# A change to a kernel

A Trainium2 kernel in Tile. Each change is traced through the code before it is run; then its result is given, and at the end why.

## The inputs

From the reference program:

~~~python
D_MODEL = 1024
BATCH = 1
SEQ = 512
DEPTH = 2
GRID_W = 64
CTX_LEN = 256
D_CONV = 512
CONV_K = 31
D_SSD = 512
SSD_HEADDIM = 64
SSD_HEADS = D_SSD // SSD_HEADDIM
SSD_GROUPS = 2
SSD_STATE = 128
SSD_CONV_K = 5
SSD_CHUNK = 128
D_BC = SSD_GROUPS * SSD_STATE
D_XBC = D_SSD + 2 * D_BC
D_MIX = D_CONV + D_SSD
D_IN = 2 * D_CONV + D_SSD + D_XBC + 2 * SSD_HEADS
MOE_GROUPS = 4
MOE_PER_GROUP = 4
N_EXPERTS = MOE_GROUPS * MOE_PER_GROUP
MOE_TOPK = 2
EXPERT_FF = 256
RMS_EPS = 1e-6
LN_EPS = 1e-5
kernel_name = "hymba_conformer_ssd_hmoe_prefix_dit"
_drawn_inputs = setup_inputs
def setup_inputs(seed: int = 0) -> dict:
    key = jax.random.key(seed)
    ks = iter(jax.random.split(key, 40))
    f32 = jnp.float32
    def nrm(shape, scale):
        return scale * jax.random.normal(next(ks), shape, f32)
    def gain(shape):
        return 1.0 + nrm(shape, 0.02)
    dt0 = jnp.exp(jax.random.uniform(next(ks), (DEPTH, 2, SSD_HEADS), f32,
                                     math.log(1e-3), math.log(1e-1)))
    return {
        "x": nrm((BATCH, SEQ, D_MODEL), 1.0),
        "c": nrm((BATCH, D_MODEL), 1.0),
        "ctx": nrm((BATCH, CTX_LEN, D_MODEL), 1.0),
        "c_ctx": nrm((D_MODEL,), 1.0),
        "w_ada": nrm((DEPTH, D_MODEL, 6 * D_MODEL), 0.5 * D_MODEL ** -0.5),
        "b_ada": nrm((DEPTH, 6 * D_MODEL), 0.02),
        "g_mix": gain((DEPTH, D_MODEL)),
        "g_ffn": gain((DEPTH, D_MODEL)),
        "w_in": nrm((DEPTH, D_MODEL, D_IN), D_MODEL ** -0.5),
        "conv_w": nrm((DEPTH, CONV_K, D_CONV), CONV_K ** -0.5),
        "conv_b": nrm((DEPTH, D_CONV), 0.02),
        "conv_ln_g": gain((DEPTH, D_CONV)),
        "conv_ln_b": nrm((DEPTH, D_CONV), 0.02),
        "ssd_conv_w": nrm((DEPTH, SSD_CONV_K, D_XBC), SSD_CONV_K ** -0.5),
        "ssd_conv_b": nrm((DEPTH, D_XBC), 0.02),
        "dt_bias": dt0 + jnp.log(-jnp.expm1(-dt0)),
        "a_log": jnp.log(jax.random.uniform(next(ks), (DEPTH, 2, SSD_HEADS), f32, 1.0, 16.0)),
        "d_skip": gain((DEPTH, SSD_HEADS)),
        "ssd_norm_g": gain((DEPTH, D_SSD)),
        "w_out": nrm((DEPTH, D_MIX, D_MODEL), D_MIX ** -0.5),
        "w_router_group": nrm((DEPTH, D_MODEL, MOE_GROUPS), D_MODEL ** -0.5),
        "b_router_group": nrm((DEPTH, MOE_GROUPS), 0.01),
        "w_router_expert": nrm((DEPTH, D_MODEL, N_EXPERTS), D_MODEL ** -0.5),
        "b_router_expert": nrm((DEPTH, N_EXPERTS), 0.01),
        "w_gate": nrm((DEPTH, N_EXPERTS, D_MODEL, EXPERT_FF), D_MODEL ** -0.5),
        "w_up": nrm((DEPTH, N_EXPERTS, D_MODEL, EXPERT_FF), D_MODEL ** -0.5),
        "w_down": nrm((DEPTH, N_EXPERTS, EXPERT_FF, D_MODEL), EXPERT_FF ** -0.5),
        "g_final": gain((D_MODEL,)),
    }
def setup_inputs(seed=0):
    import zlib
    import numpy as np
    out = dict(_drawn_inputs(seed))
    spreads = {}
    factors = {'ctx': 3.786,
     'c_ctx': 3.158,
     'g_mix': 3.989,
     'g_ffn': 3.431,
     'conv_b': 4.487,
     'conv_ln_g': 7.657,
     'conv_ln_b': 6.524,
     'ssd_conv_b': 4.738,
     'd_skip': 64.0,
     'ssd_norm_g': 6.37,
     'b_router_group': 8.0,
     'b_router_expert': 8.0,
     'g_final': 9.855}
    for name, (base, spread) in spreads.items():
        noise = np.random.default_rng([zlib.crc32(name.encode()), seed]).standard_normal(out[name].shape)
        drawn = base * np.exp(spread * noise) if base else spread * noise
        out[name] = jnp.asarray(drawn.astype(out[name].dtype))
    for name, factor in factors.items():
        out[name] = (out[name] * factor).astype(out[name].dtype)
    return out
~~~

## The kernel

This version passes the check below. Parts that the changes do not touch are left out, as marked.

~~~python
from contextlib import ExitStack
import concourse.bass as bass
import concourse.tile as tile
from concourse import mybir
from concourse.bass import ds
from concourse._compat import with_exitstack
F32 = mybir.dt.float32
F32R = mybir.dt.float32r
BF = mybir.dt.bfloat16
I32 = mybir.dt.int32
AF = mybir.ActivationFunctionType
OP = mybir.AluOpType
AX = mybir.AxisListType
PSUM = bass.MemoryType.PSUM
DRAM = bass.MemoryType.DRAM
P = 128
D = 1024
NL, NX = 512, 256
NT = NL + NX
K8 = 8
NE = 16
NH = 8
RMS_EPS = 1e-6
LN_EPS = 1e-5
EXTRA = (5, 1)
MAXOV = (11, 7)
def bcast(src, offset, ap):
    return bass.AP(tensor=src.tensor, offset=src.offset + offset, ap=ap)
@with_exitstack
def hybrid_kernel(ctx: ExitStack, tc: tile.TileContext, x, c, ctxt, c_ctx, w_ada, b_ada, g_mix, g_ffn,
# ... lines 31 to 35 left out
    V, G, S, T = nc.vector, nc.gpsimd, nc.scalar, nc.tensor
    const = ctx.enter_context(tc.tile_pool(name="const", bufs=1))
    main = ctx.enter_context(tc.tile_pool(name="main", bufs=1))
    sml = ctx.enter_context(tc.tile_pool(name="sml", bufs=2))
    psum = ctx.enter_context(tc.tile_pool(name="psum", bufs=2, space=PSUM))
    dram = ctx.enter_context(tc.tile_pool(name="dram", bufs=1, space=DRAM))
    def mm_tile():
        return psum.tile([P, 1024], F32, name="mm")
    def tp_tile():
        return psum.tile([P, 512], F32, name="tp")
    def sm_tile():
        return psum.tile([P, 512], F32, name="sm")
    def chunk(src, i):
        return src[i * P:(i + 1) * P, :].rearrange("p (s f) -> p s f", s=2)
    def halves(t):
        return t.rearrange("p (s f) -> p s f", s=2)
    def load_x():
        t = main.tile([P, 2, 6, 512], F32, name="bigA")
        for src, c0, c1 in ((x, 0, 4), (ctxt, 4, 6)):
            for h in range(2):
                nc.sync.dma_start(out=t[:, h, c0:c1, :],
                                  in_=src[0].rearrange("(c p) (s f) -> s p c f", p=P, s=2)[h])
        return t
    start_stack = ExitStack()
    startp = start_stack.enter_context(tc.tile_pool(name="startp", bufs=1))
    crow = startp.tile([16, P], F32, name="crow")
    nc.sync.dma_start(out=crow[0:8, :], in_=c[0].rearrange("(k p) -> k p", p=P))
    nc.sync.dma_start(out=crow[8:16, :], in_=c_ctx.rearrange("(k p) -> k p", p=P))
    X = load_x()
    ones = const.tile([P, P], F32, name="ones")
    V.memset(ones, 1.0)
    inv512 = const.tile([P, P], F32, name="inv512")
    V.memset(inv512, 1.0 / 512.0)
    def tri(name, pat, cm, op, dt=F32):
        t = const.tile([P, P], dt, name=name)
        G.affine_select(out=t, in_=ones, pattern=[[pat, P]], compare_op=op, fill=0.0, base=0,
                        channel_multiplier=cm)
        return t
    ident = tri("ident", 1, -1, OP.is_equal)
    LE = tri("LE", 1, -1, OP.is_ge)
    GE = tri("GE", -1, 1, OP.is_ge)
    GT = tri("GT", -1, 1, OP.is_gt)
    LT = tri("LT", 1, -1, OP.is_gt)
    LTb = const.tile([P, P], BF, name="LTb")
    V.tensor_copy(LTb, LT)
    onesb = const.tile([P, P], BF, name="onesb")
    V.memset(onesb, 1.0)
    sel8 = const.tile([P, 4, 2], F32, name="sel8")
    G.affine_select(out=sel8, in_=ones[:, 0:8].rearrange("p (j s) -> p j s", s=2),
                    pattern=[[-32, 4], [-1, 2]], compare_op=OP.is_equal, fill=0.0, base=0,
                    channel_multiplier=1)
    selsum = const.tile([P, 20], F32, name="selsum")
    tmp4 = startp.tile([P, 4, 20], F32, name="tmp4")
    G.affine_select(out=tmp4, in_=ones[:, 0:80].rearrange("p (j s) -> p j s", s=20),
                    pattern=[[-32, 4], [-1, 20]], compare_op=OP.is_equal, fill=0.0, base=0,
                    channel_multiplier=1)
    V.tensor_reduce(selsum, tmp4.rearrange("p j s -> p s j"), axis=AX.X, op=OP.add)
    iota128 = const.tile([P, P], F32, name="iota128")
    G.iota(iota128, pattern=[[1, P]], base=0, channel_multiplier=0, allow_small_or_imprecise_dtypes=True)
    tokid = const.tile([P, 6], F32, name="tokid")
    G.iota(tokid, pattern=[[P, 6]], base=0, channel_multiplier=1, allow_small_or_imprecise_dtypes=True)
    base16 = const.tile([P, 16], F32, name="base16")
    G.iota(base16, pattern=[[P, 16]], base=0, channel_multiplier=0, allow_small_or_imprecise_dtypes=True)
    zrow = const.tile([P, 8], F32, name="zrow")
    V.memset(zrow, 0.0)
    mhalf = const.tile([P, 8], F32, name="mhalf")
    V.memset(mhalf, -0.5)
    def columns(rows, n, name, pool=const):
        ps = sm_tile()
        T.transpose(ps[:, :n], rows, ident[:n, :n])
        t = pool.tile([P, n], F32, name=name)
        V.tensor_copy(t, ps[:, :n])
        return t
    ccol = columns(crow, 16, "ccol", startp)
    csil = startp.tile([P, 16], F32, name="csil")
    S.activation(csil, ccol, AF.Silu)
    cstat = const.tile([P, K8, 16, 2], F32, name="cstat")
    V.tensor_copy(cstat, csil.rearrange("p (s k) -> p k s", s=2)[:, :, None, :].to_broadcast([P, K8, 16, 2]))
    start_stack.close()
    dtb = const.tile([P, 2, 16], F32, name="dtb")
    alog = const.tile([P, 2, 16], F32, name="alog")
    dsk = const.tile([P, 2, 8], F32, name="dsk")
    rb = const.tile([P, 2, 20], F32, name="rb")
    wr = const.tile([P, 2, K8, 32], F32, name="wr")
    pcol = const.tile([P, 120], F32, name="pcol")
    cwcol = [const.tile([P, 124], F32, name=f"cwcol{l}") for l in range(2)]
    av = const.tile([P, 2, 16], F32, name="av")
    def params():
        prow = main.tile([120, P], F32, name="t4", bufs=8)
# ... lines 125 to 127 left out
        cwrow = main.tile([124, 2, P], F32, name="t4", bufs=8)
# ... lines 129 to 148 left out
    def ada_steps(l, t):
        bt = main.tile([P, 512], F32, name="ad", bufs=3)
        nc.sync.dma_start(out=bt, in_=bcast(b_ada, l * 6144 + t * 2048, [[512, 4], [0, 32], [1, 512]]))
        gm = None
        if t != 1:
            gm = main.tile([P, 512], F32, name="ad", bufs=3)
# ... lines 155 to 159 left out
        ps = sm_tile()
        for k in range(K8):
            w = main.tile([P, 2048], F32, name="wraw", bufs=3)
# ... lines 163 to 172 left out
        if t == 0:
            ps = sm_tile()
            for cc in range(4):
                T.matmul(ps[:, cc * 8:cc * 8 + 8], sb[:, cc * P:(cc + 1) * P],
                         sel8.rearrange("p j s -> p (j s)"), start=True, stop=True)
            at = const.tile([P, 4, 4, 2], F32, name=f"adaT{l}")
            V.tensor_copy(at.rearrange("p c j s -> p (c j s)"), ps[:, 0:32])
            adaT[l] = at
        else:
            ad = dram.tile([P, 512], F32, name=f"ada{l}{t}")
# ... lines 183 to 186 left out
    def ada_fill(n):
        while n and queue:
            if next(queue[0], "end") == "end":
                queue.pop(0)
            else:
                n -= 1
    def shift1(l, k, s):
        return adaT[l][:, k % 4, k // 4, s:s + 1]
    def gain1(l, k, s):
        return adaT[l][:, k % 4, 2 + k // 4, s:s + 1]
    def row_bcast(l, *which, tile=None):
        r = main.tile([P, 2, 2, 512], F32, name="wraw", bufs=3) if tile is None else tile
        for i, (t, jj, s) in enumerate(which):
            nc.sync.dma_start(out=r[:, i], in_=bcast(adad[l, t], (64 * jj + s) * 512,
                                                     [[0, P], [32 * 512, 2], [1, 512]]))
        return [r[:, i] for i in range(len(which))]
    def rstd_of(ss, n, width, eps):
        ms = sml.tile([P, 8], F32, name="ms")
        V.tensor_scalar(ms[:, :n], ss[:, :n], 1.0 / width, eps, op0=OP.mult, op1=OP.add)
        r = sml.tile([P, 8], F32, name="rstd")
        G.tensor_tensor(r[:, :n], ms[:, :n], mhalf[:, :n], op=OP.pow)
        return r
    streams = ((0, 4, 0, NL, 0), (4, 6, NL, NT, 1))
    def sumsq(src, ss, i):
        junk = main.tile([P, D], F32, name="t4", bufs=8)
        S.activation(halves(junk), src, AF.Square, accum_out=ss[:, i:i + 1])
    def quarters():
        return [main.tile([P, 4, NT], F32R, name="Hq", bufs=4) for _ in range(4)]
    def modulate(src, n, hi, lo, scale, bias, mode):
        t = main.tile([P, 512], F32, name="t4", bufs=8)
        if mode == 0:
            V.tensor_scalar(t[:, :n], src, scale, bias, op0=OP.mult, op1=OP.add)
        else:
            S.activation(t[:, :n], src, AF.Identity, scale=scale, bias=bias)
        S.copy(hi, t[:, :n])
        (G if mode == 2 else V).tensor_sub(lo, t[:, :n], hi)
    def xcol(X, i, k):
        return X[:, k // 4, i, (k % 4) * P:(k % 4 + 1) * P]
    def norm_in(l, X, begin):
        ss = sml.tile([P, 8], F32, name="ss")
        for c0, c1, t0, t1, s in streams:
            for i in range(c0, c1):
                sumsq(X[:, :, i, :], ss, i)
            r = rstd_of(ss[:, c0:c1], c1 - c0, D, RMS_EPS)
            for i in range(c0, c1):
                V.tensor_scalar(X[:, :, i, :], X[:, :, i, :], r[:, i - c0:i - c0 + 1], None, op0=OP.mult)
        raw = None
        if l == 0:
            st = ExitStack()
            raw = st.enter_context(tc.tile_pool(name="rawp", bufs=1)).tile([P, K8, NT], F32, name="raw")
            for c0, c1, t0, t1, s in streams:
                for k in range(K8):
                    ps = tp_tile()
                    for i in range(c0, c1):
                        T.transpose(ps[:, (i - c0) * P:(i - c0 + 1) * P], xcol(X, i, k), ident)
                    (S.copy if k % 2 else V.tensor_copy)(raw[:, k, t0:t1], ps[:, :t1 - t0])
            for _ in ada_steps(0, 0):
# ... lines 244 to 250 left out
        for c0, c1, t0, t1, s in streams if l else ((0, 0, 0, NT, 0),):
            for k in range(K8):
                for d0, d1, s in ((t0, t1, s),) if l else ((0, NL, 0), (NL, NT, 1)):
                    n = d1 - d0
                    if raw is None:
                        src = tp_tile()[:, :n]
                        for i in range(c0, c1):
                            T.transpose(src[:, (i - c0) * P:(i - c0 + 1) * P], xcol(X, i, k), ident)
                        mode = k % 2
                    else:
# ... lines 261 to 267 left out
    def load_w(src, c0, n, extra=None):
# ... lines 269 to 271 left out
        for k0 in range(0, K8, kper):
            t = main.tile([P, kper, w], F32, name="wp", bufs=2)
# ... lines 274 to 280 left out
    def split_w(raw, eng):
        parts = []
        kper = K8 // len(raw)
        for t in raw:
            hi = main.tile([P, kper, t.shape[2]], F32R, name="t4", bufs=8)
            lo = main.tile([P, kper, t.shape[2]], F32R, name="t4", bufs=8)
            S.copy(hi, t)
            eng.tensor_sub(lo, t, hi)
            parts.append((hi, lo))
        return [(lambda k, a, b, q=q: parts[k // kper][q][:, k % kper, a:b]) for q in range(2)]
    def weights(reqs, eng):
        raw = [load_w(*reqs[0])]
        nxt = None
        for i in range(len(reqs)):
            cur = nxt if nxt is not None else split_w(raw.pop(0), eng)
            nxt = None
            if i + 1 < len(reqs):
                raw.append(load_w(*reqs[i + 1]))
                nxt = split_w(raw.pop(0), eng)
            yield cur
    def mm3(dst, k, lh, ll, rh, rl):
        T.matmul(dst, lh, rh, start=(k == 0), stop=False)
        T.matmul(dst, lh, rl, start=False, stop=False)
        T.matmul(dst, ll, rh, start=False, stop=(k == K8 - 1))
    for l in range(2):
# ... lines 306 to 324 left out
        mixp = mix_stack.enter_context(tc.tile_pool(name=f"mix{l}", bufs=1))
        xz = main.tile([P, 2, 6, 512], F32, name="bigA")
        xs, zs = xz[:, 0], xz[:, 1]
        BT = mixp.tile([P, 2, NT], F32, name="BT")
        CT = mixp.tile([P, 2, NT], F32, name="CT")
        def vtile():
            t = mixp.tile([P, 4, NT], F32, name="v")
            return [t[:, i] for i in range(4)]
        vt = vtile()
        def proj_T(wh, wl, full):
            ps = mm_tile()
            for k in range(K8):
                for t0, t1 in ((0, NL), (NL, NT))[:2 if full else 1]:
                    mm3(ps[:, t0:t1], k, wh(k, 0, P), wl(k, 0, P),
                        hh(k, t0, t1), hl(k, t0, t1))
            return ps
        ng = NL if last else NT
        for i in range(4):
            wh, wl = first.pop() if first else next(stream)
            ps = proj_T(wh, wl, not last)
            S.activation(vt[i][:, :ng], ps[:, :ng], AF.Sigmoid)
# ... lines 346 to 350 left out
        dtr = mixp.tile([P, 2, 6, 8], F32, name="dtr")
        def z_chunk(half, i, wh, wl):
            n = 272 if half == 0 else 256
            only_dt = last and i >= 4
            if only_dt and half == 1:
                return
            a = 256 if only_dt else 0
# ... lines 358 to 371 left out
        dts = mixp.tile([P, 2, 6, 8], F32, name="dts")
        dA = mixp.tile([P, 2, 6, 8], F32, name="dA")
        f96 = lambda t: t.rearrange("p d c h -> p (d c h)")
        u = sml.tile([P, 96], F32, name="sp_u")
        den = sml.tile([P, 96], F32, name="sp_d")
        V.tensor_scalar(den, f96(dtr), -1.0, None, op0=OP.mult)
        V.tensor_tensor(den, den, f96(dtr), op=OP.min)
        S.activation(u, den, AF.Exp)
        V.tensor_scalar(den, u, 2.0, None, op0=OP.add)
        V.reciprocal(den, den)
        V.tensor_mul(u, u, den)
        s2 = sml.tile([P, 96], F32, name="sp_s")
        V.tensor_mul(s2, u, u)
        hn = sml.tile([P, 96], F32, name="sp_h")
        V.tensor_scalar(hn, s2, 2.0 / 17.0, 2.0 / 15.0, op0=OP.mult, op1=OP.add)
        for d in (13, 11, 9, 7, 5, 3, 1):
            V.tensor_mul(hn, hn, s2)
            V.tensor_scalar(hn, hn, 2.0 / d, None, op0=OP.add)
        V.tensor_mul(hn, hn, u)
        V.scalar_tensor_tensor(f96(dts), f96(dtr), 0.0, hn, op0=OP.max, op1=OP.add)
        V.tensor_mul(dA, dts, av[:, l].rearrange("p (d h) -> p d h", d=2)[:, :, None, :].to_broadcast([P, 2, 6, 8]))
        ps = sm_tile()
        dAf, dAb = dA[:, 0].rearrange("p c h -> p (c h)"), dA[:, 1].rearrange("p c h -> p (c h)")
        for a, b, m, r in ((0, 48, LE, dAf), (48, 96, GE, dAb), (96, 144, GT, dAf), (144, 192, LT, dAb),
                           (192, 288, ones, f96(dA))):
            T.matmul(ps[:, a:b], m, r, start=True, stop=True)
        ex = mixp.tile([P, 3, 2, 6, 8], F32, name="ex")
        S.activation(ex.rearrange("p q d c h -> p (q d c h)"), ps[:, :288], AF.Exp)
        V.tensor_mul(ex[:, 1], ex[:, 1], dts)
        cum = mixp.tile([P, 2, 6, 8], F32, name="cum")
        V.tensor_copy(f96(cum), ps[:, 0:96])
        pt = tp_tile()
        T.transpose(pt[0:96, 0:P], f96(cum), ident)
        cumT = main.tile([P, 512], F32, name="ad", bufs=3)
        V.tensor_copy(cumT[0:96, 0:P], pt[0:96, 0:P])
        cumd = dram.tile([96, P], F32, name=f"cumd{l}")
        nc.sync.dma_start(out=cumd, in_=cumT[0:96, 0:P])
        def t2_tile():
            return mixp.tile([P, 512], F32, name="t2", bufs=2)
        def hbc(t, d, c, n):
            return t[:, d, c, :, None].to_broadcast([P, NH, n])
        def hview(t):
            return t.rearrange("p (h q) -> p h q", h=NH)
        def xbc_tile(ct):
            wh, wl = next(stream)
            full = not (last and ct >= 6)
            ps = proj_T(wh, wl, full)
            xpt = main.tile([P, 776], F32, name="t4", bufs=8)
            for a, b in ((0, 2), (514, 518), (774, 776)):
                G.memset(xpt[:, a:b], 0.0)
            S.copy(xpt[:, 2:514], ps[:, 0:512])
            n = 512
            if full:
                S.copy(xpt[:, 518:774], ps[:, 512:768])
                n = 772
            xa = main.tile([P, 772], F32, name="t4", bufs=8)
            for tap in range(5):
                col = pcol[:, 40 + (l * 5 + tap) * 8 + ct:41 + (l * 5 + tap) * 8 + ct]
                if tap == 0:
                    V.tensor_scalar(xa[:, :n], xpt[:, 0:n], col, None, op0=OP.mult)
                else:
                    V.scalar_tensor_tensor(xa[:, :n], xpt[:, tap:tap + n], col, xa[:, :n],
                                           op0=OP.mult, op1=OP.add)
            bcol = pcol[:, 24 + l * 8 + ct:25 + l * 8 + ct]
            segs = ((0, 512, 0), (512, 768, 516))[:2 if full else 1]
            for t0, t1, a0 in segs:
                if ct < 4:
                    dst = xa[:, a0:a0 + t1 - t0]
                elif ct < 6:
                    dst = BT[:, ct - 4, t0:t1]
                else:
                    dst = CT[:, ct - 6, t0:t1]
                S.activation(dst, xa[:, a0:a0 + t1 - t0], AF.Silu, bias=bcol)
                if ct < 4:
                    pt = tp_tile()
                    nch = (t1 - t0) // P
                    for q in range(nch):
                        T.transpose(pt[:, q * P:(q + 1) * P], dst[:, q * P:(q + 1) * P], ident)
                    c0 = t0 // P
                    S.copy(xs[:, c0:c0 + nch, ct * P:(ct + 1) * P],
                           pt[:, :nch * P].rearrange("p (c f) -> p c f", f=P))
        for ct in cts[:6]:
            xbc_tile(ct)
            ada_fill(1 + ct % 2)
        def rest():
            for ct in cts[6:]:
                xbc_tile(ct)
                yield
            wh, wl = next(stream)
            for i in range(6):
                z_chunk(1, i, wh, wl)
                if i % 2:
                    yield
        ada_fill(99)
        left = rest()
        def fill(n):
            for _ in range(n):
                next(left, None)
        def tapc(k, ct):
            return cwcol[l][:, k * 4 + ct:k * 4 + ct + 1]
        acc = mixp.tile([P, 4, NT], F32, name="acc")
        def conv_lat(ct, eng):
            src, dst = vt[ct], acc[:, ct]
            eng.tensor_scalar(dst[:, :NL], src[:, :NL], tapc(15, ct), None, op0=OP.mult)
            s3 = src[:, :NL].rearrange("p (r w) -> p r w", w=64)
            d3 = dst[:, :NL].rearrange("p (r w) -> p r w", w=64)
            for k in range(31):
# ... lines 479 to 484 left out
                else:
# ... lines 486 to 488 left out
                    da, sa = dst[:, b0 * 64:b1 * 64], src[:, (b0 + o) * 64:(b1 + o) * 64]
                eng.scalar_tensor_tensor(da, sa, tapc(k, ct), da, op0=OP.mult, op1=OP.add)
        def conv_ctx(ct, eng):
            src, dst = vt[ct], acc[:, ct]
            eng.tensor_scalar(dst[:, NL:NT], src[:, NL:NT], tapc(15, ct), None, op0=OP.mult)
            for k in range(31):
                o = k - 15
                if o == 0:
                    continue
                a0, a1 = NL + max(0, -o), NT - max(0, o)
                eng.scalar_tensor_tensor(dst[:, a0:a1], src[:, a0 + o:a1 + o], tapc(k, ct), dst[:, a0:a1],
                                         op0=OP.mult, op1=OP.add)
        for ct in range(4):
            conv_lat(ct, V)
            if not last:
                conv_ctx(ct, V)
        def ln_steps():
# ... lines 506 to 513 left out
            for t0, t1 in ((0, NL), (NL, NT))[:1 if last else 2]:
                T.matmul(pm[:, t0:t1], inv512, sq[:, t0:t1], start=True, stop=True)
            V.tensor_tensor(acc[:, :, :ng], acc[:, :, :ng], pm[:, None, :ng].to_broadcast([P, 4, ng]), op=OP.subtract)
            sq2 = vtile()
            for ct in range(4):
                S.activation(sq2[ct][:, :ng], acc[:, ct, :ng], AF.Square)
            for ct in (1, 2, 3):
                G.tensor_add(sq2[0][:, :ng], sq2[0][:, :ng], sq2[ct][:, :ng])
            yield
            n = ng // P
            ps = sm_tile()
            for i in range(n):
                T.matmul(ps[:, i:i + 1], sq2[0][:, i * P:(i + 1) * P], ones[:, 0:1], start=True, stop=True)
            r = rstd_of(ps, n, 512.0, LN_EPS)
            yield
            pr = mm_tile()
            for i in range(n):
                T.matmul(pr[:, i * P:(i + 1) * P], r[:, i:i + 1].to_broadcast([P, P]), ident, start=True, stop=True)
            V.tensor_mul(acc[:, :, :ng], acc[:, :, :ng], pr[:, None, :ng].to_broadcast([P, 4, ng]))
            for ct in range(4):
                S.activation(acc[:, ct, :ng], acc[:, ct, :ng], AF.Silu, scale=pcol[:, 8 + 4 * l + ct:9 + 4 * l + ct],
                             bias=pcol[:, 16 + 4 * l + ct:17 + 4 * l + ct])
            yield
        ln = ln_steps()
# ... lines 538 to 540 left out
        sng = main.tile([P, 512], F32, name="ad", bufs=3)
        nc.sync.dma_start(out=sng, in_=bcast(ssd_norm_g, l * 512, [[0, P], [1, 512]]))
        Sa, Sb, Sc = [main.tile([P, 4, 512], F32, name="wraw", bufs=3) for _ in range(3)]
        St = {4: [Sa[:, 0], Sa[:, 1]], 5: [Sa[:, 2], Sa[:, 3]], 1: [Sb[:, 0], Sb[:, 1]],
              2: [Sb[:, 2], Sb[:, 3]], 0: [Sc[:, 0], None], 3: [None, Sc[:, 1]]}
        v4 = lambda t: t.rearrange("p d (h q) -> p d h q", h=NH)
        both = lambda t, c, n: t[:, :, c, :, None].to_broadcast([P, 2, NH, n])
        for c in (4, 5, 0, 3, 1, 2):
            xw = main.tile([P, 2, 512], F32, name="t4", bufs=8)
            G.tensor_mul(v4(xw), hview(xs[:, c, :])[:, None].to_broadcast([P, 2, NH, 64]), both(ex[:, 1], c, 64))
            pt = tp_tile()
            for g in range(2):
                T.transpose(pt[:, g * P:(g + 1) * P], BT[:, g, c * P:(c + 1) * P], ident)
            Bt = t2_tile()
            V.tensor_copy(Bt[:, :256], pt[:, :256])
            for d in range(2):
                if St[c][d] is None:
                    continue
                ps = sm_tile()
                for g in range(2):
                    T.matmul(ps[:, g * 256:(g + 1) * 256], Bt[:, g * P:(g + 1) * P],
                             xw[:, d, g * 256:(g + 1) * 256], start=True, stop=True)
                S.copy(St[c][d], ps)
        fill(1)
        chain = ((4, 5, 0, 1, 2), (5, 4, 3, 2, 1))
        for i in range(1, 5):
            for d in range(2):
                c0, c1 = chain[d][i - 1], chain[d][i]
                t = mixp.tile([P, 512], F32, name="Y", bufs=3)
                V.tensor_mul(hview(t), hview(St[c0][d]), hbc(ex[:, 2], d, c1, 64))
                (G if d else V).tensor_add(St[c1][d], St[c1][d], t)
        ln_fill()
        fill(1)
        ln_fill()
        prev = ({5: 4, 0: 5, 1: 0, 2: 1, 3: 2}, {4: 5, 3: 4, 2: 3, 1: 2, 0: 1})
        def prep(c):
            for d in range(2):
                e = E[c % 2][d]
                nc.sync.dma_start(out=e.rearrange("p h q -> p (h q)"),
                                  in_=bcast(cumd, (d * 48 + c * 8) * P, [[0, P], [1, NH * P]]))
                for h in range(NH):
                    S.activation(e[:, h, :], e[:, h, :], AF.Relu, scale=-1.0, bias=cum[:, d, c, h:h + 1])
                S.activation(e, e, AF.Exp, scale=-1.0)
                G.affine_select(out=e, in_=e, pattern=[[0, NH], [(1, -1)[d], P]],
                                compare_op=OP.is_ge, fill=0.0, base=0, channel_multiplier=(-1, 1)[d])
        def fin(c):
            dirs = [d for d in range(2) if c in prev[d]]
            pf = mm_tile()
            for d in dirs:
                H = St[prev[d][c]][d]
                for g in range(2):
                    T.matmul(pf[:, d * 512 + g * 256:d * 512 + (g + 1) * 256], CT[:, g, c * P:(c + 1) * P],
                             H[:, g * 256:(g + 1) * 256], start=True, stop=True)
            Y = mixp.tile([P, 512], F32, name="Y", bufs=3)
            G.tensor_mul(hview(Y), hview(xs[:, c, :]), dsk[:, l, :, None].to_broadcast([P, NH, 64]))
            for i, d in enumerate(dirs):
                t = t2_tile()
                V.tensor_mul(hview(t), hview(pf[:, d * 512:(d + 1) * 512]), hbc(ex[:, 0], d, c, 64))
                (V if i else G).tensor_add(Y, Y, t)
            pq = sm_tile()
            for g in range(2):
                T.matmul(pq[:, g * P:(g + 1) * P], BT[:, g, c * P:(c + 1) * P], CT[:, g, c * P:(c + 1) * P],
                         start=True, stop=True)
            for d in range(2):
                e = E[c % 2][d].rearrange("p (g h) q -> p g h q", g=2)
                V.tensor_mul(e, e, pq[:, :256].rearrange("p (g q) -> p g q", g=2)[:, :, None, :].to_broadcast([P, 2, 4, P]))
            G.tensor_mul(v4(xdt), hview(xs[:, c, :])[:, None].to_broadcast([P, 2, NH, 64]), both(dts, c, 64))
            pyT = sm_tile()
            for h in range(0, NH, 2):
                for d in range(2):
                    for j in range(2):
                        T.matmul(pyT[64 * j:64 * j + 64, h * 64:h * 64 + P], xdt[:, d, (h + j) * 64:(h + j + 1) * 64],
                                 E[c % 2][d][:, h + j, :], start=(d == 0), stop=(d == 1))
            yT = t2_tile()
            S.copy(yT, pyT)
            py = tp_tile()
            for f in range(4):
                T.transpose(py[:, f * P:(f + 1) * P], yT[:, f * P:(f + 1) * P], ident)
            V.tensor_add(Y, Y, py)
            V.tensor_mul(Y, Y, zs[:, c, :])
            junk = E[c % 2][0][:, 0:4].rearrange("p h q -> p (h q)")
            ss = sml.tile([P, 8], F32, name="ss")
            S.activation(junk, Y, AF.Square, accum_out=ss[:, 0:1])
            r = rstd_of(ss, 1, 512.0, RMS_EPS)
            V.scalar_tensor_tensor(Y, Y, r[:, 0:1], sng, op0=OP.mult, op1=OP.mult)
            pt = tp_tile()
            for f in range(4):
                T.transpose(pt[:, f * P:(f + 1) * P], Y[:, f * P:(f + 1) * P], ident)
            p3 = pt.rearrange("p (f t) -> p f t", f=4)
            S.copy(mss[0][:, :, c * P:(c + 1) * P], p3)
            V.tensor_sub(mss[1][:, :, c * P:(c + 1) * P], p3, mss[0][:, :, c * P:(c + 1) * P])
        fill(99)
        for _ in ln:
            pass
        mss = [main.tile([P, 4, NT], F32R, name="Hq", bufs=4) for _ in range(2)]
        mcv = [main.tile([P, 4, NT], F32R, name="Hq", bufs=4) for _ in range(2)]
        mh = lambda k, a, b: (mcv, mss)[k // 4][0][:, k % 4, a:b]
        ml = lambda k, a, b: (mcv, mss)[k // 4][1][:, k % 4, a:b]
        act_streams = streams[:1 if last else 2]
        load_wo = lambda n4: load_w(w_out[l], 256 * n4, 256)
        def residual(i):
            src = (chunk(xsave, i) if last else chunk(x[0], i)) if i < 4 else chunk(ctxt[0], i - 4)
            nc.sync.dma_start(out=X1[:, :, i, :], in_=src)
        def out_proj(n4, w, i0):
            wh, wl = w
            cs = slice(256 * (n4 % 2), 256 * (n4 % 2) + 256)
            ps = mm_tile()[:, 0:512]
            for i in range(i0, i0 + 2):
                d = ps[:, (i - i0) * 256:(i - i0 + 1) * 256]
                for k in range(K8):
                    mm3(d, k, mh(k, i * P, (i + 1) * P), ml(k, i * P, (i + 1) * P), wh(k, 0, 256), wl(k, 0, 256))
            t = main.tile([P, 2, 256], F32, name="ad", bufs=3)
            V.tensor_mul(t, ps.rearrange("p (c f) -> p c f", c=2),
                         rows[i0 // 4][:, n4 // 2, None, cs].to_broadcast([P, 2, 256]))
            xc = X1[:, n4 // 2, i0:i0 + 2, cs]
            V.tensor_add(xc, xc, t)
        X1 = xz
        order = tuple(range(ng // P))
        K3 = mixp.tile([P, 3, NH, P], F32, name="v")
        E = ((K3[:, 0], K3[:, 1]), (K3[:, 2], Sc[:, 2:4].rearrange("p a (h q) -> p (a h) q", q=P)))
        def split_conv(cts):
            for ct in cts:
                S.copy(mcv[0][:, ct, :ng], acc[:, ct, :ng])
                (V if ct % 2 else G).tensor_sub(mcv[1][:, ct, :ng], acc[:, ct, :ng], mcv[0][:, ct, :ng])
        prep(0)
        split_conv(range(4))
        acc2 = mixp.tile([P, 3, 2, 512], F32, name="acc")
        xdt = acc2[:, 0]
        rows = row_bcast(l, *[(1, 0, st[4]) for st in act_streams], tile=acc2[:, 1:3])
        ws = {}
        for c in order:
            if c < order[-1]:
                prep(c + 1)
            fin(c)
            residual(c)
            if c < 2:
                ws[c] = split_w(load_wo(c), (V, G)[c])
            if c % 2:
                for n4 in range(2):
                    out_proj(n4, ws[n4], c - 1)
        for n4 in range(2, 4):
            ws[n4] = split_w(load_wo(n4), G)
        for n4 in range(2, 4):
            for i0 in order[::2]:
                out_proj(n4, ws[n4], i0)
        mix_stack.close()
        moe_stack = ExitStack()
        moep = moe_stack.enter_context(tc.tile_pool(name=f"moe{l}", bufs=1))
        nchk = 4 if last else 6
        ntok = nchk * P
        E_x, M_x = EXTRA[l], MAXOV[l]
        nblk = NE + M_x
        nst = (NE + E_x) * P
        h2d = dram.tile([ntok, D], F32, name=f"h2d{l}")
        ysl = dram.tile([nst + 1, D], F32, name=f"ysl{l}")
        nc.sync.dma_start(out=ysl[nst:nst + 1, :].rearrange("o (p k) -> (o p) k", p=P), in_=zrow)
        h2q = [main.tile([P, 4, NT], F32, name="Hq", bufs=4) for _ in range(2)]
        for c0, c1, t0, t1, s in act_streams:
            gr, sr = row_bcast(l, (2, 0, s), (1, 1, s))
            for i in range(c0, c1):
                ss = sml.tile([P, 8], F32, name="ss")
                sumsq(X1[:, :, i, :], ss, 0)
                r = rstd_of(ss, 1, D, RMS_EPS)
                h2 = main.tile([P, D], F32, name="t4", bufs=8)
                V.scalar_tensor_tensor(halves(h2), X1[:, :, i, :], r[:, 0:1], gr, op0=OP.mult, op1=OP.mult)
                V.tensor_add(halves(h2), halves(h2), sr)
                nc.scalar.dma_start(out=h2d[i * P:(i + 1) * P, :], in_=h2)
                for h in range(2):
                    pt = tp_tile()
                    for k in range(4):
                        T.transpose(pt[:, k * P:(k + 1) * P], h2[:, (4 * h + k) * P:(4 * h + k + 1) * P], ident)
                    S.copy(h2q[h][:, :, i * P:(i + 1) * P], pt.rearrange("p (k t) -> p k t", k=4))
        pl = mm_tile()
        for kk in range(2):
# ... lines 715 to 718 left out
        lp = main.tile([P, NT], F32, name="t4", bufs=8)
        V.tensor_copy(lp[:, :ntok], pl[:, :ntok])
        pg = sm_tile()
        for i in range(nchk):
            T.matmul(pg[:, i * 20:(i + 1) * 20], lp[:, i * P:(i + 1) * P], selsum, start=True, stop=True)
        def rt(name, *shape, dt=F32):
            return moep.tile([P, *shape], dt, name=name)
        C = nchk
        lg = rt("lg", C, 20)
        V.tensor_add(lg, pg[:, :C * 20].rearrange("p (c e) -> p c e", c=C), rb[:, l, None, :].to_broadcast([P, C, 20]))
        L4, L16 = lg[:, :, 0:4], lg[:, :, 4:20]
        def bc4(t, n=4):
            return t[:, :, None].to_broadcast([P, C, n])
        def first_onehot(vals, mx, name):
            eq = rt(name + "e", C, 4)
            V.tensor_tensor(eq, vals, bc4(mx), op=OP.is_equal)
            for j in range(1, 4):
                V.tensor_max(eq[:, :, j], eq[:, :, j], eq[:, :, j - 1])
            oh = rt(name, C, 4)
            V.tensor_copy(oh[:, :, 0], eq[:, :, 0])
            V.tensor_sub(oh[:, :, 1:4], eq[:, :, 1:4], eq[:, :, 0:3])
            return oh
        gmax = rt("gmax", C)
        V.tensor_reduce(gmax, L4, axis=AX.X, op=OP.max)
        ge = rt("ge", C, 4)
        V.tensor_sub(ge, L4, bc4(gmax))
        S.activation(ge, ge, AF.Exp)
        gprob = rt("gprob", C)
        V.tensor_reduce(gprob, ge, axis=AX.X, op=OP.add)
        V.reciprocal(gprob, gprob)
        ohg = first_onehot(L4, gmax, "ohg")
        el16 = rt("el16", C, 4, 4)
        V.tensor_mul(el16, L16.rearrange("p c (g e) -> p c g e", g=4), ohg[:, :, :, None].to_broadcast([P, C, 4, 4]))
        el = rt("el", C, 4)
        V.tensor_reduce(el, el16.rearrange("p c g e -> p c e g"), axis=AX.X, op=OP.add)
        emax = rt("emax", C)
        V.tensor_reduce(emax, el, axis=AX.X, op=OP.max)
        V.tensor_sub(el, el, bc4(emax))
        S.activation(el, el, AF.Exp)
        v1 = rt("v1", C)
        V.tensor_reduce(v1, el, axis=AX.X, op=OP.max)
        oh1 = first_onehot(el, v1, "oh1")
        el2 = rt("el2", C, 4)
        V.scalar_tensor_tensor(el2, oh1, -2.0, el, op0=OP.mult, op1=OP.add)
        v2 = rt("v2", C)
        V.tensor_reduce(v2, el2, axis=AX.X, op=OP.max)
# ... lines 765 to 772 left out
        OH = rt("OH", 2, C, 16)
        for q, o in enumerate((oh1, oh2)):
            V.tensor_mul(OH[:, q].rearrange("p c (g e) -> p c g e", g=4), ohg[:, :, :, None].to_broadcast([P, C, 4, 4]),
                         o[:, :, None, :].to_broadcast([P, C, 4, 4]))
        OHs = rt("OHs", C, 16, dt=BF)
        V.tensor_add(OHs, OH[:, 0], OH[:, 1])
        pk = sm_tile()
        T.matmul(pk[:, :C * 16], LTb, OHs.rearrange("p c e -> p (c e)"), start=True, stop=True)
        T.matmul(pk[:, 256:256 + C * 16], onesb, OHs.rearrange("p c e -> p (c e)"), start=True, stop=True)
        tot = pk[:, 256:256 + C * 16].rearrange("p (c e) -> p c e", e=16)
        cum = rt("cum", C + 1, 16)
        V.memset(cum[:, 0], 0.0)
        for i in range(C):
            V.tensor_add(cum[:, i + 1], cum[:, i], tot[:, i])
        cnt = cum[:, C]
        R = rt("R", C, 16)
        V.tensor_add(R, pk[:, :C * 16].rearrange("p (c e) -> p c e", e=16), cum[:, :C])
        nov = rt("nov", 16)
        V.tensor_scalar(nov, cnt, 128.0, None, op0=OP.is_gt)
# ... lines 792 to 801 left out
        V.tensor_sub(Dv, ninc, nov)
        V.tensor_scalar(Dv, Dv, 128.0, 128.0 * (NE - 1), op0=OP.mult, op1=OP.add)
        V.tensor_sub(Dv, Dv, base16)
        SL = rt("SL", C, 16)
        V.scalar_tensor_tensor(SL, R, 128.0, Dv[:, None, :].to_broadcast([P, C, 16]), op0=OP.is_ge, op1=OP.mult)
        V.tensor_add(SL, SL, R)
        V.tensor_add(SL, SL, base16[:, None, :].to_broadcast([P, C, 16]))
        V.tensor_mul(OH, OH, SL[:, None].to_broadcast([P, 2, C, 16]))
        slot = rt("slot", 2, C)
        V.tensor_reduce(slot, OH, axis=AX.X, op=OP.add)
        sloti = rt("sloti", 2, C, dt=I32)
        V.tensor_copy(sloti, slot)
        slotc = rt("slotc", 2, C, dt=I32)
        V.tensor_scalar(slotc, slot, float(nst), None, op0=OP.min)
        bi, ri = rt("bi", 2, C, dt=I32), rt("ri", 2, C, dt=I32)
        V.tensor_scalar(bi, sloti, 7, None, op0=OP.arith_shift_right)
        V.tensor_scalar(ri, sloti, 127, None, op0=OP.bitwise_and)
# ... lines 819 to 821 left out
        RK = [main.tile([P, C, P], F32, name="t4", bufs=8) for q in range(2)]
        for q in range(2):
            V.tensor_tensor(RK[q], iota128[:, None, :].to_broadcast([P, C, P]),
                            rf[:, q, :, None].to_broadcast([P, C, P]), op=OP.is_equal)
        BO = rt("BO", 2 * C, nblk, 2)
        V.tensor_tensor(BO[:, :, :, 0], iota128[:, None, :nblk].to_broadcast([P, 2 * C, nblk]),
                        bf.rearrange("p q c -> p (q c)")[:, :, None].to_broadcast([P, 2 * C, nblk]), op=OP.is_equal)
        V.tensor_mul(BO[:, :, :, 1], BO[:, :, :, 0],
                     wts.rearrange("p q c -> p (q c)")[:, :, None].to_broadcast([P, 2 * C, nblk]))
        for q in range(2):
            V.tensor_mul(BO[:, q * C:(q + 1) * C, :, 0], BO[:, q * C:(q + 1) * C, :, 0],
                         tokid[:, :C, None].to_broadcast([P, C, nblk]))
        pt = sm_tile()
        for i in range(2 * C):
            T.matmul(pt[:, :nblk * 2], RK[i // C][:, i % C, :], BO[:, i].rearrange("p b v -> p (b v)"),
                     start=(i == 0), stop=(i == 2 * C - 1))
        pt3 = pt[:, :nblk * 2].rearrange("p (b v) -> p b v", v=2)
        idx = rt("idx", nblk, dt=I32)
        V.tensor_copy(idx, pt3[:, :, 0])
        cw = rt("cw", nblk)
        V.tensor_copy(cw, pt3[:, :, 1])
        eb = moep.tile([1, M_x + 1], F32, name="eb")
        ebc = moep.tile([1, M_x, 16], F32, name="ebc")
        V.tensor_tensor(ebc, ninc[0:1, None, :].to_broadcast([1, M_x, 16]),
                        iota128[0:1, :M_x, None].to_broadcast([1, M_x, 16]), op=OP.is_le)
        V.tensor_reduce(eb[:, :M_x], ebc, axis=AX.X, op=OP.add)
        V.tensor_scalar(eb[:, :M_x], eb[:, :M_x], float(NE - 1), None, op0=OP.min)
        V.tensor_scalar(eb[:, M_x:], ninc[0:1, 15:16], float(E_x), None, op0=OP.max)
        ebi = moep.tile([1, M_x + 1], I32, name="ebi")
        V.tensor_copy(ebi, eb)
        idxd = dram.tile([M_x, P], I32, name=f"idxd{l}")
        cwd = dram.tile([M_x, P], F32, name=f"cwd{l}")
        ebd = dram.tile([M_x, 1], I32, name=f"ebd{l}")
# ... lines 855 to 866 left out
        def load_expert(e, kind):
            if kind == 0:
                ts = [moep.tile([P, 6144], F32, name="we", bufs=1)]
            elif kind == 1:
                ts = [main.tile([P, 3072], F32, name="Hq", bufs=4) for _ in range(2)]
            else:
                ts = [main.tile([P, 2048], F32, name="wraw", bufs=3) for _ in range(3)]
# ... lines 874 to 876 left out
            W = []
# ... lines 878 to 893 left out
        def gather(icol):
            xg = main.tile([P, D], F32, name="t4", bufs=8)
            G.indirect_dma_start(out=xg, out_offset=None, in_=h2d,
                                 in_offset=bass.IndirectOffsetOnAxis(ap=icol, axis=0))
            return xg
        def turn(xg):
            xT = main.tile([P, K8, P], F32, name="t4", bufs=8)
            xg3 = xg.rearrange("t (p k) -> t k p", k=K8)
            for h in range(2):
                pt = tp_tile()
                for k in range(4):
                    T.transpose(pt[:, k * P:(k + 1) * P], xg3[:, 4 * h + k, :], ident)
                (S.copy if h else V.tensor_copy)(xT[:, 4 * h:4 * h + 4, :], pt.rearrange("p (k t) -> p k t", k=4))
            return xT
        def up(w, xT, wcol):
            ph = sm_tile()
            for q in range(2):
                for k in range(K8):
                    T.matmul(ph[:, q * 256:(q + 1) * 256], xT[:, k, :], w[q][k], start=(k == 0), stop=(k == K8 - 1))
            hid = main.tile([P, 512], F32, name="ad", bufs=3)
            S.activation(hid[:, 0:256], ph[:, 0:256], AF.Silu)
            V.scalar_tensor_tensor(hid[:, 0:256], hid[:, 0:256], wcol, ph[:, 256:512], op0=OP.mult, op1=OP.mult)
            return hid
        def turn_hid(hid):
            pt = sm_tile()
            h3 = hid[:, 0:256].rearrange("t (p k) -> t k p", k=2)
            for k in range(2):
                T.transpose(pt[:, k * P:(k + 1) * P], h3[:, k, :], ident)
            V.tensor_copy(hid[:, 256:512], pt[:, 0:256])
            return hid[:, 256:512].rearrange("p (k t) -> p k t", k=2)
        def down(w, hT, dst):
            py = mm_tile()
            for h in range(2):
                for k in range(2):
                    T.matmul(py[:, h * 512:(h + 1) * 512], hT[:, k, :], w[2][k][:, h * 512:(h + 1) * 512],
                             start=(k == 0), stop=(k == 1))
            y = main.tile([P, D], F32, name="t4", bufs=8)
            V.tensor_copy(y[:, 0:512], py[:, 0:512])
            S.copy(y[:, 512:1024], py[:, 512:1024])
            if dst is not None:
                nc.scalar.dma_start(out=dst, in_=y)
            return y
        nb = NE + E_x
        ws, hids = {}, {}
        def fetch(b):
            if b < NE:
                e = b
            else:
                e = nc.sync.value_load(ebi[0:1, b - NE:b - NE + 1], min_val=0, max_val=NE - 1)
            ws[b] = load_expert(e, (0, 1, 1, 2)[b % 4])
            return gather(idx[:, b:b + 1])
# ... lines 945 to 956 left out
        with tc.For_i(E_x, nrun) as i:
            ic = moep.tile([P, 1], I32, name="icl")
            nc.sync.dma_start(out=ic, in_=idxd[ds(i, 1)].rearrange("a p -> p a"))
            wc = moep.tile([P, 1], F32, name="wcl")
            nc.sync.dma_start(out=wc, in_=cwd[ds(i, 1)].rearrange("a p -> p a"))
            ec = moep.tile([1, 1], I32, name="ecl")
# ... lines 963 to 966 left out
            icf = moep.tile([P, 1], F32, name="icf")
            V.tensor_copy(icf, ic)
            for c0, c1, t0, t1, s in act_streams:
                for j in range(c0, c1):
                    pick = moep.tile([P, P], F32, name="pick")
# ... lines 972 to 975 left out
                    t = main.tile([P, D], F32, name="t4", bufs=8)
# ... lines 977 to 981 left out
        for c0, c1, t0, t1, s in act_streams:
            for i in range(c0, c1):
                ya = main.tile([P, D], F32, name="t4", bufs=8)
                yb = main.tile([P, D], F32, name="t4", bufs=8)
# ... lines 986 to 994 left out
        X = X1
        if not last:
            xsave = dram.tile([NL, D], F32, name="xsave")
            for i in range(4):
                nc.scalar.dma_start(out=chunk(xsave, i), in_=X[:, :, i, :])
    gf = main.tile([P, D], F32, name="t4", bufs=8)
    nc.sync.dma_start(out=gf, in_=bcast(g_final, 0, [[0, P], [1, D]]))
    ss = sml.tile([P, 8], F32, name="ss")
# ... lines 1003 to 1005 left out
    for i in range(4):
        o = main.tile([P, D], F32, name="t4", bufs=8)
        V.scalar_tensor_tensor(halves(o), X[:, :, i, :], r[:, i:i + 1], halves(gf), op0=OP.mult, op1=OP.mult)
        nc.sync.dma_start(out=out[0, i * P:(i + 1) * P, :], in_=o)
_INS = ["x", "c", "ctx", "c_ctx", "w_ada", "b_ada", "g_mix", "g_ffn", "w_in", "conv_w", "conv_b",
# ... lines 1011 to 1013 left out
_OUTS = [((1, 512, 1024), "float32")]
def kernel(**inputs):
# ... lines 1016 to 1022 left out
    for name in _INS:
        a = _np.ascontiguousarray(inputs[name])
        arrays[f"in_{name}_dram"] = a
        args.append(nc.dram_tensor(f"in_{name}_dram", a.shape, _mybir.dt.from_np(a.dtype), kind="ExternalInput").ap())
    for i, (shape, dtype) in enumerate(_OUTS):
        dt = _mybir.dt.from_np(_np.dtype(dtype))
        args.append(nc.dram_tensor(f"out_{i}_dram", shape, dt, kind="ExternalOutput").ap())
# ... lines 1030 to 1035 left out
~~~

## The check

Each version is built for the chip and then run in the instruction-level simulator with its race detector on. The run must end, and the outputs must be finite and agree with the reference within bounds. A version can fail by a data race, a semaphore race, a deadlock, NaN or inf, wrong values, a read of memory that it has not written, or a refusal by the build. The simulator fills memory that was never written with NaN and refuses most reads of bytes that still belong to an earlier tile. Tile gives a tile its slot at its first write; tiles of one tag take their slots in the order in which the code first writes them, while other ready work may be reordered; a deadlock over slots is found when the kernel is built. The race detector takes semaphore waits and drains, with what follows from them, as order. Queue order serves between TensorE's matmuls and transposes, except in the row-tile case below; on another engine it does not order a compute instruction's write after an earlier compute instruction's read, whatever the distance. It also counts as data races, when nothing orders them, two engines on one PSUM bank and 32-partition quadrant, reads included; two matmuls from different row tiles of one tiling mode into one bank and quadrant; and two Pool instructions in which different Q7 cores both read or both write the same 16 partitions, the cores being counted from each operand's start partition. A wait on an engine's compute instruction covers its earlier compute instructions. Most reads of SBUF or PSUM bytes last written under another tensor's name are refused, padding included.

## Change 1, to the kernel above

~~~diff
--- before.py
+++ after.py
@@ -398,12 +398,12 @@
         ex = mixp.tile([P, 3, 2, 6, 8], F32, name="ex")
         S.activation(ex.rearrange("p q d c h -> p (q d c h)"), ps[:, :288], AF.Exp)
         V.tensor_mul(ex[:, 1], ex[:, 1], dts)
-        cum = mixp.tile([P, 2, 6, 8], F32, name="cum")
-        V.tensor_copy(f96(cum), ps[:, 0:96])
+        ncum = mixp.tile([P, 2, 6, 8], F32, name="ncum")
+        V.tensor_scalar(f96(ncum), ps[:, 0:96], -1.0, None, op0=OP.mult)
         pt = tp_tile()
-        T.transpose(pt[0:96, 0:P], f96(cum), ident)
+        T.transpose(pt[0:96, 0:P], f96(ncum), ident)
         cumT = main.tile([P, 512], F32, name="ad", bufs=3)
-        V.tensor_copy(cumT[0:96, 0:P], pt[0:96, 0:P])
+        V.tensor_scalar(cumT[0:96, 0:P], pt[0:96, 0:P], -1.0, None, op0=OP.mult)
         cumd = dram.tile([96, P], F32, name=f"cumd{l}")
         nc.sync.dma_start(out=cumd, in_=cumT[0:96, 0:P])
         def t2_tile():
@@ -578,12 +578,15 @@
                 e = E[c % 2][d]
                 nc.sync.dma_start(out=e.rearrange("p h q -> p (h q)"),
                                   in_=bcast(cumd, (d * 48 + c * 8) * P, [[0, P], [1, NH * P]]))
+                G.affine_select(out=e, in_=e, pattern=[[0, NH], [(1, -1)[d], P]],
+                                compare_op=OP.is_ge, fill=-1e30, base=0, channel_multiplier=(-1, 1)[d])
                 for h in range(NH):
-                    S.activation(e[:, h, :], e[:, h, :], AF.Relu, scale=-1.0, bias=cum[:, d, c, h:h + 1])
-                S.activation(e, e, AF.Exp, scale=-1.0)
-                G.affine_select(out=e, in_=e, pattern=[[0, NH], [(1, -1)[d], P]],
-                                compare_op=OP.is_ge, fill=0.0, base=0, channel_multiplier=(-1, 1)[d])
-        def fin(c):
+                    S.activation(e[:, h, :], e[:, h, :], AF.Exp, bias=ncum[:, d, c, h:h + 1])
+        def scores(c):
+            pq = sm_tile()
+            for g in range(2):
+                T.matmul(pq[:, g * P:(g + 1) * P], BT[:, g, c * P:(c + 1) * P], CT[:, g, c * P:(c + 1) * P],
+                         start=True, stop=True)
             dirs = [d for d in range(2) if c in prev[d]]
             pf = mm_tile()
             for d in dirs:
@@ -591,20 +594,18 @@
                 for g in range(2):
                     T.matmul(pf[:, d * 512 + g * 256:d * 512 + (g + 1) * 256], CT[:, g, c * P:(c + 1) * P],
                              H[:, g * 256:(g + 1) * 256], start=True, stop=True)
+            for d in range(2):
+                e = E[c % 2][d].rearrange("p (g h) q -> p g h q", g=2)
+                V.tensor_mul(e, e, pq[:, :256].rearrange("p (g q) -> p g q", g=2)[:, :, None, :].to_broadcast([P, 2, 4, P]))
+            G.tensor_mul(v4(xdt), hview(xs[:, c, :])[:, None].to_broadcast([P, 2, NH, 64]), both(dts, c, 64))
             Y = mixp.tile([P, 512], F32, name="Y", bufs=3)
             G.tensor_mul(hview(Y), hview(xs[:, c, :]), dsk[:, l, :, None].to_broadcast([P, NH, 64]))
             for i, d in enumerate(dirs):
                 t = t2_tile()
                 V.tensor_mul(hview(t), hview(pf[:, d * 512:(d + 1) * 512]), hbc(ex[:, 0], d, c, 64))
                 (V if i else G).tensor_add(Y, Y, t)
-            pq = sm_tile()
-            for g in range(2):
-                T.matmul(pq[:, g * P:(g + 1) * P], BT[:, g, c * P:(c + 1) * P], CT[:, g, c * P:(c + 1) * P],
-                         start=True, stop=True)
-            for d in range(2):
-                e = E[c % 2][d].rearrange("p (g h) q -> p g h q", g=2)
-                V.tensor_mul(e, e, pq[:, :256].rearrange("p (g q) -> p g q", g=2)[:, :, None, :].to_broadcast([P, 2, 4, P]))
-            G.tensor_mul(v4(xdt), hview(xs[:, c, :])[:, None].to_broadcast([P, 2, NH, 64]), both(dts, c, 64))
+            return Y
+        def inside(c, Y):
             pyT = sm_tile()
             for h in range(0, NH, 2):
                 for d in range(2):
@@ -618,11 +619,11 @@
                 T.transpose(py[:, f * P:(f + 1) * P], yT[:, f * P:(f + 1) * P], ident)
             V.tensor_add(Y, Y, py)
             V.tensor_mul(Y, Y, zs[:, c, :])
-            junk = E[c % 2][0][:, 0:4].rearrange("p h q -> p (h q)")
             ss = sml.tile([P, 8], F32, name="ss")
-            S.activation(junk, Y, AF.Square, accum_out=ss[:, 0:1])
+            S.activation(yT, Y, AF.Square, accum_out=ss[:, 0:1])
             r = rstd_of(ss, 1, 512.0, RMS_EPS)
             V.scalar_tensor_tensor(Y, Y, r[:, 0:1], sng, op0=OP.mult, op1=OP.mult)
+        def turn_y(c, Y):
             pt = tp_tile()
             for f in range(4):
                 T.transpose(pt[:, f * P:(f + 1) * P], Y[:, f * P:(f + 1) * P], ident)
@@ -667,17 +668,25 @@
         acc2 = mixp.tile([P, 3, 2, 512], F32, name="acc")
         xdt = acc2[:, 0]
         rows = row_bcast(l, *[(1, 0, st[4]) for st in act_streams], tile=acc2[:, 1:3])
-        ws = {}
+        ws, units, Ys = {}, [], {}
         for c in order:
+            Ys[c] = scores(c)
             if c < order[-1]:
                 prep(c + 1)
-            fin(c)
-            residual(c)
+            if units:
+                out_proj(*units.pop(0))
+            if c:
+                turn_y(c - 1, Ys[c - 1])
+                residual(c - 1)
+            inside(c, Ys[c])
             if c < 2:
                 ws[c] = split_w(load_wo(c), (V, G)[c])
-            if c % 2:
-                for n4 in range(2):
-                    out_proj(n4, ws[n4], c - 1)
+            if c and c % 2 == 0:
+                units += [(n4, ws[n4], c - 2) for n4 in range(2)]
+        turn_y(c, Ys[c])
+        residual(c)
+        for u in units + [(n4, ws[n4], c - 1) for n4 in range(2)]:
+            out_proj(*u)
         for n4 in range(2, 4):
             ws[n4] = split_w(load_wo(n4), G)
         for n4 in range(2, 4):
~~~

### Trace

1. The diff in order.
 - Hunk 1: `cum` becomes `ncum` (mixp, same shape [P,2,6,8]), written by a VectorE multiply by -1 from PSUM. The transpose takes `ncum`, and the copy into `cumT` multiplies by -1 again.
 - Hunk 2: in `prep`, the select moves before the activations with fill -1e30. Relu plus one whole-tile Exp becomes eight in-place Exps with bias `ncum`. `fin` is cut, and `scores` begins with `pq` (tag sm).
 - Hunk 3: `scores` keeps `pf` (tag mm), then the E product, `xdt`, and `Y` (tag Y, 3 slots) with `t` (tag t2, 2 slots), and returns Y. `inside` begins.
 - Hunk 4: the Square's junk output moves from E to `yT`; `turn_y` is split off.
 - Hunk 5: the chunk loop is pipelined through `units` and `Ys`.

2. Sign of the decay. Old: `Relu` gives max(0, cum_p - e) with e = cum_q, then Exp of its negative. New: Exp(cum_q + ncum_p) = Exp(cum_q - cum_p). `cumd` must still hold +cum: ncum is transposed, then multiplied by -1, and both negations are exact. Where do the two forms differ? Only where cum_q > cum_p. `LE` and `GE` make cum a forward sum for d=0 and a reverse sum for d=1. The kept side is q-p >= 0 for d=0 (pattern 1, multiplier -1) and p-q >= 0 for d=1. The definition of `av` is left out, but its name and the old clamp fit a negative decay. With dA <= 0, the kept exponent is at most 0 on both sides, so the clamp was idle there.

3. The masked side. The select replaces those entries with -1e30 before any Exp, so a positive exponent never reaches Exp. -1e30 plus a modest bias stays finite, far below exp's low saturation, and exp tends to 0 there; -1e30 is finite in fp32. No inf times 0 can arise in the product with `pq`. The finding is equality with the old fill of 0.

4. Operand legality. `V.tensor_scalar(f96(ncum), ps[:, 0:96], ...)` reads one PSUM input into SBUF fp32, allowed for VectorE. The second reads `pt[0:96, 0:P]`, also PSUM, at partition 0. `affine_select` on GpSimd has only SBUF operands: K3 slices or `Sc[:,2:4]`. The bias `ncum[:, d, c, h:h+1]` is a [P,1] fp32 pointer, as the Trainium skill's ScalarE page provides. Is `cum` still read under its old meaning? The printed readers were the transpose and the Relu bias, both replaced. The MoE's `cum = rt("cum", C + 1, 16)` is a new assignment before use.

5. E buffers. E[0] is K3[:,0] and K3[:,1]; E[1] is K3[:,2] and Sc[:,2:4]. Trip 0: `prep(0)` ran before the loop, scores(0) multiplies E[0], prep(1) writes E[1], inside(0) reads E[0]. Trip 1: scores(1) uses E[1], then prep(2) rewrites E[0] after inside(0) in program order. Trip 5: scores(5) uses E[1], no prep, inside(5). Could the prep DMA overrun the matmuls of inside? They are accesses to the same tile slices, so Tile draws the write-after-read wait on the TensorE instruction. The old junk write into E[c%2][0] is gone; no other reader used that ordering. `Sc[:,0]` and `Sc[:,1]` hold states 0 and 3 and are not overlapped by `Sc[:,2:4]`.

6. `xdt` = acc2[:,0], one buffer. scores(c) writes it on GpSimd; inside(c) reads it on TensorE; scores(c+1) comes after inside(c) in code. One generation is live at a time, with Tile's wait between. acc2 also holds `rows` in [:,1:3], disjoint.

7. Pool Y. Is Y[c] live past its slots? Y0 is made in scores(0); trip 1 makes Y1, then turn_y(0) reads Y0 last. Trip 2 makes Y2, then turn_y(1). Y3 takes Y0's slot, whose last reader is already earlier. Two are live at most, out of 3; the eight chain temporaries finish before. No slot cycle arises.

8. Pool t2, two slots. scores takes one or two `t`, each consumed by the following add; inside takes `yT`. Its readers are four transposes, then `S.activation(yT, Y, AF.Square, ...)` overwrites it. Y at that point depends on `py`, the transposes' result, through `V.tensor_add(Y, Y, py)`, so the Square comes after them. Both are [P,512] fp32.

9. PSUM. mm takes 2x2 banks, tp 2, sm 2: 8 in all, unchanged. sm order per trip is pq, pyT. mm is pf, then one out_proj tile. tp is pt of turn_y, then py. Each is evacuated by an instruction that needs no later tile of its tag: pq by the E product, pf by the two multiplies, pyT by `S.copy(yT, pyT)`. For c=4 or 5 only one direction of pf is written and the same one read, through `dirs`. pyT writes partitions 64j with full 128-row contraction, so these are column tiles; d=1 follows d=0 for each column range with no foreign start between them in that quadrant pair.

10. `units`, layer 0. c=2 adds (0,.,0),(1,.,0). c=3 pops the first. c=4 pops the second, then adds (0,.,2),(1,.,2). c=5 pops one. The tail runs (1,.,2), then i0 = c-1 = 4 for both. Every pair (n4 0 or 1; i0 0, 2, 4) is run once. Layer 1, c=0..3: c=2 adds two, c=3 pops one, the tail runs (1,.,0) and i0=2 twice. Complete.

11. Are inputs ready? Units for i0=0 enter after trip 2's `turn_y(1)` and `residual(1)`; i0=2 after trip 4's turn_y(3) and residual(3); the last after the tail's turn_y and residual. mss and X1 are therefore written before out_proj in each case.

12. X1 aliases xs and zs (`X1 = xz`). Does `residual(c-1)` destroy data still needed? xs chunk c-1 is last read in scores(c-1), zs chunk c-1 in inside(c-1), both in trip c-1. The residual follows in trip c, touching chunk c-1 only. out_proj on chunks i0, i0+1 touches finished chunks.

13. Weights. `ws[0]` and `ws[1]` hold t4 tiles; load_w is partly left out, so their exact count is not formed. In the loop no new t4 user appears: the junk is yT, and out_proj's `t` uses ad (`sng` plus two). ws[2] is made after the last user of ws[0] in the code, the tail units, as before. No circular slot wait results.

14. Weighing. No fault was found. The riskiest new accesses are the deferred `turn_y(c - 1, Ys[c - 1])` and the residual over xs/zs, closed by `bufs=3` on Y and by inside(c-1) preceding the residual. The numerical risk is the lost clamp, closed by selecting with -1e30 first. Left-out lines do not bear on these visibly. The forecast is a pass.

Verdict before the run: it passes the check (chance of passing: 88 in 100).

### Result

The version passed the check.

## Why change 1 passed

A near version produced NaN or inf:

~~~text
NonfiniteError: dt.float32@wraw_1961_set+1024:[[2048, 128], [1, 128]]_acted has 7189 nonfinite elements, 43.878173828125%
~~~

From that version to this one:

~~~diff
--- before.py
+++ after.py
@@ -579,4 +579,6 @@
                 nc.sync.dma_start(out=e.rearrange("p h q -> p (h q)"),
                                   in_=bcast(cumd, (d * 48 + c * 8) * P, [[0, P], [1, NH * P]]))
+                G.affine_select(out=e, in_=e, pattern=[[0, NH], [(1, -1)[d], P]],
+                                compare_op=OP.is_ge, fill=-1e30, base=0, channel_multiplier=(-1, 1)[d])
                 for h in range(NH):
                     S.activation(e[:, h, :], e[:, h, :], AF.Exp, bias=ncum[:, d, c, h:h + 1])
@@ -594,10 +596,6 @@
                              H[:, g * 256:(g + 1) * 256], start=True, stop=True)
             for d in range(2):
-                for g in range(2):
-                    e = E[c % 2][d][:, 4 * g:4 * g + 4, :]
-                    V.scalar_tensor_tensor(e, e, 1.0, pq[:, None, g * P:(g + 1) * P].to_broadcast([P, 4, P]),
-                                           op0=OP.min, op1=OP.mult)
-                G.affine_select(out=E[c % 2][d], in_=E[c % 2][d], pattern=[[0, NH], [(1, -1)[d], P]],
-                                compare_op=OP.is_ge, fill=0.0, base=0, channel_multiplier=(-1, 1)[d])
+                e = E[c % 2][d].rearrange("p (g h) q -> p g h q", g=2)
+                V.tensor_mul(e, e, pq[:, :256].rearrange("p (g q) -> p g q", g=2)[:, :, None, :].to_broadcast([P, 2, 4, P]))
             G.tensor_mul(v4(xdt), hview(xs[:, c, :])[:, None].to_broadcast([P, 2, NH, 64]), both(dts, c, 64))
             Y = mixp.tile([P, 512], F32, name="Y", bufs=3)
~~~

The easiest place to break is the masked triangle in `prep`. There cum_q - cum_p is positive, and the old `AF.Relu`, which held the exponent of `AF.Exp` at or below zero, is gone. What keeps it right is `G.affine_select(... fill=-1e30 ...)`, placed before `S.activation(e[:, h, :], e[:, h, :], AF.Exp, bias=ncum[:, d, c, h:h + 1])`: the masked entries reach Exp hugely negative and come out as 0.

The near version lacks that select. It bounded afterwards with `op0=OP.min` and then filled with 0.0, so the final numbers could have been finite, but Exp had already written infinities. The message rejects the activation's output itself.

Its region starts at element 1024 with row pitch 2048 and 128 columns. That fits `Sc[:,2:4]`, so likely E[1][1], head 0. 7189 of 128 x 128 = 16384 is the printed 43.878 percent, and stays below the 8128 entries of a strict triangle, as overflow on the masked side alone would.

The rule comes from the check and the message: a nonfinite value in an activation's output fails, even if a later line would remove it. On the kept side the exponent is non-positive up to rounding, given a negative decay, so no clamp is needed there.

On a chip. No chip run of this version is shown, and a pass in the simulator leaves that open.

The trace in hindsight. The forecast was right. Steps 2 and 3 decided it: the near version's message bears out the need for a fill before Exp, and its count is consistent with the kept side's sign. Step 14 named the deferred `turn_y` and the residual as the riskiest accesses and the lost clamp as the numerical risk; the near run points to the clamp. Recounted and holding: 8 PSUM banks, 8 chain temporaries, six units in layer 0, one direction of pf for chunks 4 and 5. Step 2 rested on the left-out definition of `av`; the pass supports the negative decay. Step 13 left the weight tiles of the partly hidden `load_w` uncounted; the build's success settles that slot doubt for this version.

To carry over. When a clamp before an exponential is removed from a masked decay matrix, check that the mask fills a large finite negative before the exponential runs; a bound or zero fill afterwards comes too late for a check that rejects nonfinite intermediates.
